# A change to a kernel

A Trainium2 kernel in Tile for eight cores. Each change is traced through the code before it is run; then its result is given, and at the end why.

## The inputs

From the reference program:

~~~python
D_MODEL = 1024
BATCH = 1
SEQ = 512
DEPTH = 1
GDN_HEADS = 8
GDN_HEAD_DIM = 128
GDN_WIDTH = GDN_HEADS * GDN_HEAD_DIM
GDN_CONV = 4
GDN_CHUNK = 64
SC_WIDTH = D_MODEL
SC_CONV = 3
N_EXPERTS = 32
TOP_K = 4
D_FF = D_MODEL
SWIGLU_LIMIT = 7.0
SWIGLU_ALPHA = 1.702
MOE_BLOCK = 128
NORM_EPS = 1e-6
IN_SPLITS = (3 * GDN_WIDTH, GDN_WIDTH, GDN_HEADS, GDN_HEADS, SC_WIDTH, SC_WIDTH, SC_WIDTH, D_MODEL, D_MODEL)
D_IN = 4 * GDN_WIDTH + 2 * GDN_HEADS + 3 * SC_WIDTH + 2 * D_MODEL
kernel_name = 'hybrid_gdn_shortconv_moe_block'
_drawn_inputs = setup_float32
def setup_float32(seed: int = 0) -> dict:
    key = jax.random.key(0)
    ks = jax.random.split(key, 20)
    f32 = jnp.float32
    L = DEPTH
    def nrm(k, shape, fan_in):
        return jax.random.normal(k, shape, f32) * (fan_in ** -0.5)
    def gain(k, shape):
        return 1.0 + 0.02 * jax.random.normal(k, shape, f32)
    def small(k, shape):
        return 0.01 * jax.random.normal(k, shape, f32)
    dt = jnp.exp(jax.random.uniform(ks[6], (L, GDN_HEADS), f32, math.log(1e-3), math.log(1e-1)))
    return {
        'x': jax.random.normal(ks[0], (BATCH, SEQ, D_MODEL), f32),
        'norm_mix_g': gain(ks[1], (L, D_MODEL)),
        'w_in': nrm(ks[2], (L, D_MODEL, D_IN), D_MODEL),
        'gdn_conv_w': nrm(ks[3], (L, GDN_CONV, 3 * GDN_WIDTH), GDN_CONV),
        'gdn_A_log': jnp.log(jax.random.uniform(ks[4], (L, GDN_HEADS), f32, 1.0, 16.0)),
        'gdn_dt_bias': dt + jnp.log(-jnp.expm1(-dt)),
        'gdn_norm_g': gain(ks[5], (L, GDN_HEAD_DIM)),
        'w_o_gdn': nrm(ks[7], (L, GDN_WIDTH, D_MODEL), GDN_WIDTH),
        'sconv_w': nrm(ks[8], (L, SC_CONV, SC_WIDTH), SC_CONV),
        'w_o_sconv': nrm(ks[9], (L, SC_WIDTH, D_MODEL), SC_WIDTH),
        'w_mix_out': nrm(ks[10], (L, D_MODEL, D_MODEL), D_MODEL),
        'norm_ffn_g': gain(ks[11], (L, D_MODEL)),
        'w_router': nrm(ks[12], (L, D_MODEL, N_EXPERTS), D_MODEL),
        'b_router': small(ks[13], (L, N_EXPERTS)),
        'w_gate_up': nrm(ks[14], (L, N_EXPERTS, D_MODEL, 2 * D_FF), D_MODEL),
        'b_gate_up': small(ks[15], (L, N_EXPERTS, 2 * D_FF)),
        'w_down': nrm(ks[16], (L, N_EXPERTS, D_FF, D_MODEL), D_FF),
        'b_down': small(ks[17], (L, N_EXPERTS, D_MODEL)),
        'norm_final_g': gain(ks[18], (D_MODEL,)),
    }
def setup_float32(seed=0):
    import zlib
    import numpy as np
    out = dict(_drawn_inputs(seed))
    spreads = {}
    factors = {'b_gate_up': 8.0, 'b_down': 8.0, 'norm_final_g': 2.911}
    for name, (base, spread) in spreads.items():
        noise = np.random.default_rng([zlib.crc32(name.encode()), seed]).standard_normal(out[name].shape)
        drawn = base * np.exp(spread * noise) if base else spread * noise
        out[name] = __import__('jax').numpy.asarray(drawn.astype(out[name].dtype))
    for name, factor in factors.items():
        out[name] = (out[name] * factor).astype(out[name].dtype)
    return out
def setup_inputs():
    return {k: jnp.asarray(v).astype(jnp.bfloat16) for k, v in setup_float32(0).items()}
~~~

## The kernel

This version passes the check below. Parts that the changes do not touch are left out, as marked.

~~~python
from contextlib import ExitStack
import concourse.bass as bass
import concourse.tile as tile
from concourse import mybir
AX = ("core_a", "core_b", "hbm")
F32 = mybir.dt.float32
F16 = mybir.dt.float16
BF = mybir.dt.bfloat16
I32 = mybir.dt.int32
ALU = mybir.AluOpType
ACTF = mybir.ActivationFunctionType
GROUPS = [list(range(8))]
CAP = 96
WIN = 64
N1 = 20
N2 = 8
DEP = mybir.DependencyInfo(mybir.DependencyClass.Sync, mybir.DependencyReason.DATA)
NWARM = 18
NEG = -30000.0
EPS = 1e-6
def input_shard_spec():
    return {
        "gdn_A_log": (None, AX),
        "gdn_dt_bias": (None, AX),
        "sconv_w": (None, None, AX),
        "w_o_gdn": (None, None, AX),
        "w_o_sconv": (None, None, AX),
        "w_gate_up": (None, AX, None, None),
        "b_gate_up": (None, AX, None),
        "w_down": (None, AX, None, None),
    }
def kernel(tc, ins, outs):
    nc = tc.nc
    V, A, P, T, SP = nc.vector, nc.scalar, nc.gpsimd, nc.tensor, nc.sync
    ET = mybir.EngineType
    x_d = ins["x"][0]
    w_in = ins["w_in"][0]
    out = outs[0][0]
    pid = nc.partition_id()
    with ExitStack() as st:
# ... lines 41 to 48 left out
        ps = st.enter_context(tc.psum_pool(name="ps", bufs=8))
        def bank(shape, dtype=F32, name="pb"):
            return ps.tile(shape, dtype, tag="bank", name=name)
        sco = per.tile([128, 2, 8, 512], F16, name="sco")
        scall, oall = sco[:, 0], sco[:, 1]
        mrgT = per.tile([128, 8, 64], F16, name="mrgT")
        xpk = per.tile([64, 2, 512], F16, name="xpk")
        wpk = per.tile([64, 32], F16, name="wpk")
        xall = [per.tile([128, 4, 512], F16, name=f"xall{n}") for n in range(2)]
        wall = per.tile([128, 4, 32], F16, name="wall")
        pall = sco[:, 0].bitcast(BF)
        fall = sco[:, 1].bitcast(BF)
        coll = st.enter_context(tc.collective(
            replica_groups=GROUPS, sems=10,
            shared_outs=[sco[:], mrgT[:], xall[0][:], xall[1][:], wall[:]]))
        st.enter_context(tc.manual_schedule(engines={ET.PE, ET.Activation, ET.DVE, ET.SP}))
        def xchg(i, dst, src, **kw):
            inc = coll.remote_dma_broadcast_einops(dst, src, remote_sem=coll.sems[i], **kw)
            coll.wait_inc(coll.sems[i], inc, acquire=[dst])
        rows = cst.tile([32, 128], BF, name="rows")
        rows2 = cst.tile([64, 128], BF, name="rows2")
        warm = tmp.tile([128, 512], BF, name="warm", bufs=1)
# ... lines 71 to 73 left out
        for t in range(4):
            xt = mx.tile([128, 1024], BF, name=f"xin{t}", tag="xr", bufs=4)
            SP.dma_start(out=xt[:], in_=x_d[t * 128:(t + 1) * 128, :])
            xin.append(xt)
        dums = cst.tile([128, 1], F32, name="dums")
        V.memset(dums[:], 0.0)
        dumo = cst.tile([128, 1], F32, name="dumo")
        A.activation(dumo[:], dums[:], ACTF.Softplus)
        al = cst.tile([128, 2], BF, name="al")
        rowg = cst.tile([8, 128], BF, name="rowg")
        SP.dma_start(out=rowg[:], in_=ins["norm_mix_g"][0].rearrange("(k p) -> k p", p=128))
        offs = dict(q=0, k=1024, v=2048, z=3072, xs=4112, gb=5136, gc=6160, gA=7184, gB=8208)
        wb = {}
        def load_w(n):
            wb[n] = wp.tile([128, 8, 128], BF, name=f"w_{n}", tag="wblk", bufs=11)
            SP.dma_start(out=wb[n][:], in_=w_in[:, bass.ds(pid * 128 + offs[n], 128)].rearrange("(k p) c -> p k c", p=128))
        load_w("k")
        wab = wp.tile([128, 8, 2, 8], BF, name="wab")
        SP.dma_start(out=wab[:], in_=w_in[:, 4096:4112].rearrange("(k p) (s c) -> p k s c", p=128, s=2))
        SP.dma_start(out=rows[8:20], in_=ins["gdn_conv_w"][0].rearrange("j (b c) -> (j b) c", c=1024)[:, bass.ds(pid * 128, 128)])
        SP.dma_start(out=al[:, 0:1], in_=ins["gdn_A_log"][0:1, 0:1].to_broadcast([128, 1]))
        SP.dma_start(out=al[:, 1:2], in_=ins["gdn_dt_bias"][0:1, 0:1].to_broadcast([128, 1]))
        load_w("v")
        SP.dma_start(out=rows[20:23], in_=ins["sconv_w"][0])
        SP.dma_start(out=rows[23:24], in_=ins["gdn_norm_g"][0:1])
        SP.dma_start(out=rows[24:32], in_=ins["norm_ffn_g"][0].rearrange("(k p) -> k p", p=128))
        for n in ["q", "xs", "gc", "gb", "z", "gA", "gB"]:
            load_w(n)
        SP.dma_start(out=rows2[:], in_=ins["b_gate_up"][0].rearrange("e (m c) -> (e m) c", c=128))
        xown = per.tile([64, 1024], BF, name="xown")
        SP.dma_start(out=xown[:], in_=x_d[bass.ds(pid * 64, 64), :])
        wr = per.tile([128, 8, 32], BF, name="wr")
        SP.dma_start(out=wr[:], in_=ins["w_router"][0].rearrange("(k p) c -> p k c", p=128))
        brt = per.tile([64, 32], BF, name="brt")
        SP.dma_start(out=brt[:], in_=ins["b_router"][0:1].to_broadcast([64, 32]))
        wog = wp.tile([128, 8, 128], BF, name="wog")
        wos = wp.tile([128, 8, 128], BF, name="wos")
        SP.dma_start(out=wos[:], in_=ins["w_o_sconv"][0].rearrange("(k p) c -> p k c", p=128))
        SP.dma_start(out=wog[:], in_=ins["w_o_gdn"][0].rearrange("(k p) c -> p k c", p=128))
        g3 = per.tile([128, 512], BF, name="g3")
        bdn = per.tile([64, 512], BF, name="bdn")
        chunks, cdma = {}, []
        order = [(0, j) for j in range(8)]
        for e in range(4):
            order += [(e + 1, j) for j in range(8) if e < 3] + [(e, 8 + j) for j in range(4)]
        def load_chunk(pool, i, on=None):
            e, j = order[i]
            if j < 8:
                c = pool.tile([128, 2048], BF, name=f"wgu{e}_{j}", tag="wch")
                d = SP.dma_start(out=c[:], in_=ins["w_gate_up"][0, e, j * 128:(j + 1) * 128, :])
            else:
                c = pool.tile([128, 2, 1024], BF, name=f"wdn{e}_{j}", tag="wch")
                d = SP.dma_start(out=c[:], in_=ins["w_down"][0, e].rearrange("(k p) c -> p k c", p=128)[:, 2 * (j - 8):2 * (j - 8) + 2, :])
            chunks[(e, j)] = c
            cdma.append(d)
            gate(d, cdma[-4] if len(cdma) > 3 else None)
            gate(d, on)
        nload = [0]
        def load(n, on=None):
            for _ in range(n):
                i = nload[0]
                nload[0] += 1
                load_chunk(wch1 if i < N1 or (i - N1) % (N1 + N2) >= N2 else wch2[0], i, on)
        def gate(d, on):
            if on is not None:
                tc.add_manual_dep(d.ins, on.ins.name, DEP)
        def diag(dtype, name, n=128, val=1.0):
            t = cst.tile([n, n], dtype, name=name)
            P.memset(t[:], 0.0)
            P.affine_select(out=t[:], in_=t[:], compare_op=ALU.not_equal, fill=val, base=0,
                            pattern=[[-1, n]], channel_multiplier=1)
            return t
        idf = diag(F32, "idf")
        triu = cst.tile([128, 128], F32, name="triu")
        P.memset(triu[:], 1.0)
        P.affine_select(out=triu[:], in_=triu[:], compare_op=ALU.is_ge, fill=0.0, base=0,
                        pattern=[[1, 128]], channel_multiplier=-1)
        ioh = cst.tile([128, 2, WIN], F16, name="ioh")
        P.iota(ioh[:, 0], pattern=[[1, WIN]], base=1, channel_multiplier=0, allow_small_or_imprecise_dtypes=True)
        P.iota(ioh[:, 1], pattern=[[-1, WIN]], base=WIN, channel_multiplier=0, allow_small_or_imprecise_dtypes=True)
        pwc = cst.tile([128, 4, 4], F32, name="pwc")
        for i, v in enumerate([-0.5, -1.0, 0.5, 2.718281828459045]):
            V.memset(pwc[:, i], v)
        onesf = cst.tile([128, 128], F32, name="onesf")
        V.memset(onesf[:], 1.0)
        onesh = cst.tile([128, 128], BF, name="onesh")
        V.memset(onesh[:], 1.0)
        idh = cst.tile([128, 128], F16, name="idh")
        V.tensor_copy(idh[:], idf[:])
        idb = cst.tile([128, 128], BF, name="idb")
        V.tensor_copy(idb[:], idf[:])
        tris = cst.tile([128, 128], BF, name="tris")
        V.tensor_sub(tris[:], triu[:], idf[:])
        id4 = mx.tile([128, 4, 128], F16, name="id4")
        mT4 = mx.tile([128, 4, 128], BF, name="mT4", tag="c5")
        blk4 = mx.tile([128, 4, 128], F16, name="blk4", tag="c7")
        off4 = mx.tile([128, 4, 128], F16, name="off4", tag="c8")
# ... lines 171 to 174 left out
        V.tensor_scalar(mT4[:, 0], triu[:], -1.0, -NEG, op0=ALU.add, op1=ALU.mult)
        for t_, s_ in ((id4, idh[:]), (mT4, mT4[:, 0]), (blk4, blk4[:, 0]), (off4, off4[:, 0])):
            for c in range(0 if t_ is id4 else 1, 4):
                P.tensor_copy(t_[:, c], s_)
        wu_p = bank([128, 512], name="wu_p")
        for i in range(NWARM):
            T.matmul(wu_p[:], lhsT=warm[:, 0:128], rhs=warm[:], start=True, stop=True)
        g_p = bank([128, 8], BF, name="g_p")
        T.transpose(g_p[:], rowg[:], idb[:8, :8])
        gcol = cst.tile([128, 8], F32, name="gcol")
        colv = cst.tile([128, 32], F32, name="colv")
        rT_p = []
        def load_colv_pe():
            rT_p.append(bank([128, 32], BF, name="rT_p"))
            T.transpose(rT_p[0][:], rows[:], idb[:32, :32])
        dgs = {}
        def build_dg(eng, n, taps, col0, step):
            t = mx.tile([128, 4, 128], F16, name=f"dg_{n}", tag=dict(k="c2", v="c3", q="c4", s="c13")[n])
            for j in range(taps):
                eng.tensor_scalar(t[:, j], idh[:], colv[:, col0 + step * j:col0 + step * j + 1], None, op0=ALU.mult)
            dgs[n] = t
        def powr(dst, src, which):
            n = src.shape[1]
            P.tensor_tensor(dst, src, pwc[:src.shape[0], which, 0:n], op=ALU.pow)
        ssx = cst.tile([128, 4], F32, name="ssx")
        ssx2 = cst.tile([128, 1], F32, name="ssx2")
        rx = cst.tile([128, 4], F32, name="rx")
        dgx = mx.tile([128, 4, 128], F16, name="dgx", tag="c1")
        junk = mx.tile([128, 1024], BF, name="junk", tag="jA")
        junk2 = mx.tile([128, 1024], BF, name="junk2", tag="jB")
        xT = mx.tile([128, 8, 512], F16, name="xT")
        pv = V.partition_id()
        wabs = cst.tile([128, 8, 2], BF, name="wabs")
# ... lines 208 to 218 left out
        for t in range(4):
            V.tensor_scalar(dgx[:, t], idh[:], rx[:, t:t + 1], None, op0=ALU.mult)
        V.tensor_copy(wabs[:], wab[:, :, :, bass.ds(pv, 1)].rearrange("p k s o -> p k (s o)"))
        def warmup(n):
            wu = bank([128, 512], name="wu_p")
            for _ in range(n):
                T.matmul(wu[:], lhsT=warm[:, 0:128], rhs=warm[:], start=True, stop=True)
        for j in range(2):
            for kb in range(4):
                pt = bank([128, 2, 256], name="xT_p")
                for ki in range(2):
                    k = 2 * kb + ki
                    for ti in range(2):
                        T.matmul(pt[:, ki, ti * 128:(ti + 1) * 128], lhsT=xin[2 * j + ti][:, k * 128:(k + 1) * 128], rhs=dgx[:, 2 * j + ti], start=True, stop=True)
                k = 2 * kb
                A.activation(xT[:, k, j * 256:(j + 1) * 256], pt[:, 0], ACTF.Copy, scale=gcol[:, k:k + 1])
                V.tensor_scalar(xT[:, k + 1, j * 256:(j + 1) * 256], pt[:, 1], gcol[:, k + 1:k + 2], None, op0=ALU.mult)
        alf = cst.tile([128, 2], F32, name="alf")
        V.tensor_copy(alf[:], al[:])
        neA = cst.tile([128, 1], F32, name="neA")
        P.tensor_tensor(neA[:], pwc[:, 3, 0:1], alf[:, 0:1], op=ALU.pow)
        V.tensor_scalar(neA[:], neA[:], -1.0, None, op0=ALU.mult)
        def proj(n):
            p = bank([128, 512], name=f"p_{n}")
            for k in range(8):
                T.matmul(p[:], lhsT=wb[n][:, k], rhs=xT[:, k], start=(k == 0), stop=(k == 7))
            return p
        def conv(n, taps, src):
            p = bank([128, 512], name=f"c_{n}")
            for j in range(taps):
                T.matmul(p[:], lhsT=dgs[n][:, j], rhs=src[:, j:j + 512], start=(j == 0), stop=(j == taps - 1))
            return p
        def t4(name, tag=None, bufs=None):
            return mx.tile([128, 4, 128], F16, name=name, tag=tag or name, bufs=bufs)
        def pads(n, w):
            pr = mx.tile([128, 516], F16, name=f"pr_{n}", tag=f"pr_{n}")
            P.memset(pr[:, 0:w], 0.0)
            return pr
        prk, prv, prq, prs = pads("k", 3), pads("v", 3), pads("q", 3), pads("s", 2)
        warmup(6)
        ab_p = bank([128, 4, 2], name="ab_p")
        for c in range(4):
            for k in range(8):
                T.matmul(ab_p[:, c], lhsT=xT[:, k, c * 128:(c + 1) * 128], rhs=wabs[:, k], start=(k == 0), stop=(k == 7))
        spl = cst.tile([128, 4], F32, name="spl")
        A.activation(spl[:], ab_p[:, :, 0], ACTF.Softplus, bias=alf[:, 1:2])
        tb = cst.tile([128, 4], F32, name="tb")
# ... lines 266 to 268 left out
        gg = cst.tile([128, 4], F32, name="gg")
        V.tensor_scalar(gg[:], spl[:], neA[:], None, op0=ALU.mult)
        tgs = mx.tile([128, 4, 128], F32, name="tgs", tag="jB")
# ... lines 272 to 275 left out
        beta = cst.tile([128, 4], F32, name="beta")
        V.tensor_scalar(beta[:], tb[:], 0.5, 0.5, op0=ALU.mult, op1=ALU.add)
        A.activation(prk[:, 3:515], pk[:], ACTF.Copy)
        gc_p = bank([128, 4], name="gc_p")
        T.matmul(gc_p[:], lhsT=triu[:], rhs=gg[:], start=True, stop=True)
        gb_p = bank([128, 4, 128], name="gb_p")
        for c in range(4):
            T.matmul(gb_p[:, c], lhsT=onesf[:], rhs=tgs[:, c], start=True, stop=True)
        ngc = cst.tile([128, 4], F32, name="ngc")
        V.tensor_scalar(ngc[:], gc_p[:], -1.0, None, op0=ALU.mult)
        dT = mx.tile([128, 4, 128], F32, name="dT", tag="jA")
        V.tensor_add(dT[:], gb_p[:], mT4[:])
        ekd = cst.tile([128, 4], F32, name="ekd")
# ... lines 289 to 293 left out
        def silu2(n, cp):
            th = tmp.tile([128, 512], F16, name=f"th_{n}", tag="th", bufs=1)
            A.activation(th[:], cp[:], ACTF.Tanh, scale=0.5)
            s = mx.tile([128, 512], F16, name=f"s_{n}", tag=dict(k="c11", v="c12").get(n, f"s_{n}"))
            V.scalar_tensor_tensor(s[:], in0=th[:], scalar=1.0, in1=cp[:], op0=ALU.add, op1=ALU.mult)
            return s
        DT = t4("DT", "c6")
        egb = mx.tile([128, 4, 128], F16, name="egb")
# ... lines 302 to 307 left out
        sqk = tmp.tile([128, 512], BF, name="sqk", tag="sq", bufs=1)
        V.tensor_mul(sqk[:], kT[:], kT[:])
        ss_p = bank([128, 8], name="ss_p")
        def ssum(i, s):
            for c in range(4):
                T.matmul(ss_p[:, i * 4 + c:i * 4 + c + 1], lhsT=s[:, c * 128:(c + 1) * 128], rhs=onesh[:, 0:1], start=True, stop=True)
# ... lines 314 to 319 left out
        ka = cst.tile([128, 4], F32, name="ka")
        V.tensor_scalar(ka[:], ss_p[:, 0:4], 4 * EPS, None, op0=ALU.add)
        rk2 = cst.tile([128, 4], F32, name="rk2")
        V.reciprocal(rk2[:], ka[:])
        vs = cst.tile([128, 4], F32, name="vs")
        powr(vs[:], ka[:], 2)
        V.tensor_mul(rk2[:], rk2[:], beta[:])
        AT = t4("AT0", "c16")
        for c in range(4):
            V.scalar_tensor_tensor(AT[:, c], in0=kk_p[:, c], scalar=rk2[:, c:c + 1], in1=DTa[:, c], op0=ALU.mult, op1=ALU.mult)
        TT = t4("TT0", "TT", 2)
# ... lines 331 to 334 left out
        PT = t4("PT", "c15")
        V.tensor_mul(PT[:], kk_p[:], DTb[:])
        NT = t4("NT", "c14")
        P.tensor_tensor(NT[:], PT[:], off4[:], op=ALU.mult)
        wmix = []
        def load_wmix(k0, k1):
            for k in range(k0, k1):
                w_ = wp.tile([128, 1024], BF, name=f"wmix{k}", tag="wblk", bufs=11)
                d = SP.dma_start(out=w_[:], in_=ins["w_mix_out"][0][k * 128:(k + 1) * 128, :])
                cdma.append(d)
                gate(d, cdma[-4])
                wmix.append(w_)
# ... lines 347 to 350 left out
        def fill(n=1):
            for _ in range(n):
                if fills:
                    fills.pop(0)()
        fv = {}
        def fproj(n, fin):
            def step(i):
                def f():
                    if i == 0:
                        fv["p_" + n] = bank([128, 512], name=f"p_{n}")
                    for k in (2 * i, 2 * i + 1):
                        T.matmul(fv["p_" + n][:], lhsT=wb[n][:, k], rhs=xT[:, k], start=(k == 0), stop=(k == 7))
                    if i == 3:
                        fin(fv["p_" + n])
                return f
            for i in range(4):
                fills.append(step(i))
        def evac_to(n, func=None, scale=1.0):
            def fin(p):
                t = mx.tile([128, 512], F16, name=f"e_{n}", tag=dict(xs="zs", gb="c10").get(n, f"e_{n}"))
                fv[n + "_i"] = A.activation(t[:], p[:], func or ACTF.Copy, scale=scale)
                fv[n] = t
            return fin
        fproj("xs", evac_to("xs"))
        def fin_gc(p):
            V.tensor_mul(prs[:, 2:514], p[:], fv["xs"][:])
        fproj("gc", fin_gc)
        ghalf = cst.tile([128, 1], F32, name="ghalf")
        V.tensor_scalar(ghalf[:], colv[:, 23:24], 0.5, None, op0=ALU.mult)
        def f_xo():
            xo_p = bank([128, 8, 64], BF, name="xo_p")
            for k in range(8):
                T.transpose(xo_p[:, k], xown[:, k * 128:(k + 1) * 128], idb[:64, :64])
            A.activation(xoT[:], xo_p[:], ACTF.Copy)
        xoT = mx.tile([128, 8, 64], F32, name="xoT", tag="jB")
        fproj("gb", evac_to("gb"))
        build_dg(V, "s", 3, 20, 1)
        def f_conv():
            scp = conv("s", 3, prs)
            sc = mx.tile([128, 512], F16, name="sc", tag="sc")
            d = V.tensor_mul(sc[:], scp[:], fv["gb"][:])
            load(1, d)
            xchg(0, scall, sc[:], repeat="R p f -> S p R f")
        fills.append(f_conv)
        def fin_z(p):
            t = mx.tile([128, 512], F16, name="e_z", tag="c9")
            A.activation(t[:], p[:], ACTF.Tanh, scale=0.5)
            zs = mx.tile([128, 512], F16, name="zs", tag="zs")
            V.scalar_tensor_tensor(zs[:], in0=t[:], scalar=1.0, in1=p[:], op0=ALU.add, op1=ALU.mult)
            fv["zs"] = zs
# ... lines 401 to 404 left out
        def tr4(src, name):
            p = bank([128, 4, 128], F16, name=name)
            for c in range(4):
                T.transpose(p[:, c], src[:, c], idh[:])
            return p
        def mm4(lhs, rhs, name):
            p = bank([128, 4, 128], name=name)
            for c in range(4):
                T.matmul(p[:, c], lhsT=lhs[:, c], rhs=rhs[:, c], start=True, stop=True)
            return p
        def addmm(lhs, rhs, add, name):
            p = bank([128, 4, 128], name=name + "p")
            t = t4(name, name[:2], 2 if name[:2] == "TT" else None)
            for c in range(4):
                T.matmul(p[:, c], lhsT=lhs[:, c], rhs=rhs[:, c], start=True, stop=(c < 2))
                if c >= 2:
                    T.matmul(p[:, c], lhsT=idh[:], rhs=add[:, c], start=False, stop=True)
            V.tensor_add(t[:, 0:2], p[:, 0:2], add[:, 0:2])
            A.activation(t[:, 2:4], p[:, 2:4], ACTF.Copy)
            return t
# ... lines 425 to 433 left out
        egc = cst.tile([128, 4], F32, name="egc")
        egl = cst.tile([128, 4], F32, name="egl")
        for lv in range(4):
# ... lines 437 to 443 left out
            if prev is not None:
                TT = addmm(prev, TT, TT, f"TT{lv}")
# ... lines 446 to 461 left out
            elif lv == 2:
                R0 = mx.tile([128, 4, 2, 128], F16, name="R0", tag="xr", bufs=4)
                aqT = mx.tile([128, 4, 2, 128], F16, name="aqT", tag="xr", bufs=4)
# ... lines 465 to 474 left out
        sqq = tmp.tile([128, 512], BF, name="sqq", tag="sq", bufs=1)
# ... lines 476 to 481 left out
        TT = addmm(prev, TT, TT, "TT4")
        ssum(1, sqq)
        rqe = cst.tile([128, 4], F32, name="rqe")
# ... lines 485 to 490 left out
        M, MT = t4("M", "c15"), t4("MT", "c2")
# ... lines 492 to 494 left out
        def apply(lhs, R, name):
            Rn = mx.tile([128, 4, 2, 128], F16, name=name, tag="xr", bufs=4)
            for hh in range(2):
                p = bank([128, 2, 2, 128], name=f"{name}p{hh}")
                for c in range(2):
                    T.matmul(p[:, c], lhsT=lhs[:, 2 * hh + c], rhs=R[:, 2 * hh + c], start=True, stop=True)
                if hh == 0:
                    V.tensor_copy(Rn[:, 0:2], p[:])
                else:
                    A.activation(Rn[:, 2:4], p[:], ACTF.Copy)
            return Rn
# ... lines 506 to 509 left out
        IMT = t4("IMT", "c3")
# ... lines 511 to 513 left out
        GT = addmm(M2, IMT, IMT, "GT")
        fill(2)
        UW = apply(GT, R1, "UW")
# ... lines 517 to 520 left out
        S = [None]
        def s_evac(c, sp):
            s = mx.tile([128, 128], F16, name=f"S{c + 1}")
            A.activation(s[:], sp[:], ACTF.Copy)
            S.append(s)
# ... lines 526 to 537 left out
        trq = bank([128, 128], name="trq")
        T.matmul(trq[:], lhsT=UW[:, 3, 1], rhs=aqT[:, 3, 1], start=True, stop=True)
        for c in (1, 2):
            V.scalar_tensor_tensor(AcT[:, c], in0=idh[:], scalar=egl[:, c:c + 1], in1=trp[:, c - 1, 0], op0=ALU.mult, op1=ALU.subtract)
        V.tensor_sub(QeT[:, 1:3], qg[:, 1:3], trp[:, :, 1])
        V.tensor_sub(QeT[:, 3], qg[:, 3], trq[:])
        o_p = [bank([128, 2, 128], name=f"o_p{j}") for j in range(2)]
        oraw = t4("oraw", "c7")
        sso = cst.tile([128, 4], F32, name="sso")
        ro = cst.tile([128, 4], F32, name="ro")
        dgo = t4("dgo", "c8")
        oT = mx.tile([128, 512], F16, name="oT", tag="c14")
        def o_mm(c):
            d = o_p[c // 2][:, c % 2]
            T.matmul(d, lhsT=aqT[:, c, 1], rhs=UW[:, c, 0], start=True, stop=(c == 0))
            if c > 0:
                T.matmul(d, lhsT=QeT[:, c], rhs=S[c][:], start=False, stop=True)
        def o_stat(c):
            jo = tmp.tile([128, 128], F32, name="jo", tag="jo")
            d = o_p[c // 2][:, c % 2]
            A.activation(jo[:], d, ACTF.Square, accum_out=sso[:, c:c + 1])
            V.tensor_copy(oraw[:, c], d)
        def o_pow(j):
            s_ = slice(2 * j, 2 * j + 2)
            V.scalar_tensor_tensor(sso[:, s_], in0=sso[:, s_], scalar=1.0 / 128, in1=rqe[:, s_], op0=ALU.mult, op1=ALU.add)
            powr(ro[:, s_], sso[:, s_], 0)
        def o_dg(j):
            for c in (2 * j, 2 * j + 1):
                V.tensor_scalar(dgo[:, c], idh[:], ro[:, c:c + 1], None, op0=ALU.mult)
        def o_out(j):
            oT_p = bank([128, 2, 128], name="oT_p")
            for c in range(2):
                T.matmul(oT_p[:, c], lhsT=oraw[:, 2 * j + c], rhs=dgo[:, 2 * j + c], start=True, stop=True)
            f_ = slice(256 * j, 256 * j + 256)
            d = V.scalar_tensor_tensor(oT[:, f_], in0=oT_p[:].rearrange("p c i -> p (c i)"), scalar=ghalf[:], in1=fv["zs"][:, f_], op0=ALU.mult, op1=ALU.mult)
            xchg(1 + j, oall[:, :, f_], oT[:, f_], repeat="R p f -> S p R f")
            if j == 1:
                load(3, d)
        def s_step(c):
            sp = bank([128, 128], name=f"S_p{c}")
            T.matmul(sp[:], lhsT=aqT[:, c, 0], rhs=UW[:, c, 0], start=True, stop=False)
            T.matmul(sp[:], lhsT=AcT[:, c], rhs=S[c][:], start=False, stop=True)
            s_evac(c, sp)
        o_mm(0)
# ... lines 582 to 601 left out
        wrf = mx.tile([128, 8, 32], F32, name="wrf", tag="xr", bufs=4)
        wrs = mx.tile([128, 8, 2, 32], F16, name="wrs", tag="c9")
# ... lines 604 to 606 left out
        m4 = cst.tile([64, 8], F32, name="m4")
        V.memset(m4[:], 3.0e38)
        def pos8(m):
            return 2 * (m % 4) + m // 4
        g2d = mx.tile([128, 8, 128], F16, name="g2d", tag="jA")
        for k in range(8):
            V.tensor_scalar(g2d[:, k], idh[:], colv[:, 24 + k:25 + k], None, op0=ALU.mult)
        fill(99)
        rT2_p = bank([128, 64], BF, name="rT2_p")
        T.transpose(rT2_p[:], rows2[:], idb[:64, :64])
        bcol = cst.tile([128, 64], F32, name="bcol")
# ... lines 618 to 621 left out
        mB = mx.tile([128, 512], F32, name="mB", tag="xr", bufs=4)
        V.scalar_tensor_tensor(mB[:], in0=fv["gB"][:], scalar=1.0, in1=yb_p[:], op0=ALU.add, op1=ALU.mult)
        mA = mx.tile([128, 512], F32, name="mA", tag="xr", bufs=4)
        mrg = mx.tile([128, 512], F16, name="mrg", tag="c10")
        for j in range(2):
            f_ = slice(256 * j, 256 * j + 256)
            ya_p = bank([128, 256], name="ya_p")
            for k in range(8):
                T.matmul(ya_p[:], lhsT=wog[:, k], rhs=oall[:, k, f_], start=(k == 0), stop=(k == 7))
            V.scalar_tensor_tensor(mA[:, f_], in0=fv["gA"][:, f_], scalar=1.0, in1=ya_p[:], op0=ALU.add, op1=ALU.mult)
            d = V.tensor_add(mrg[:, f_], mA[:, f_], mB[:, f_])
        xchg(3, mrgT[:], mrg[:].rearrange("p (s f) -> p s f", s=8), rearrange="R p S f -> S p R f")
        load(4, d)
# ... lines 635 to 638 left out
        hT = per.tile([128, 4, 2, 64], F32, name="hT")
        hTs = [mx.tile([128, 4, 2, 64], F16, name=f"hTs{i}", tag=f"c{12 + i}") for i in range(2)]
        for dst in (hTs[0], hT):
            for a in range(2):
                V.scalar_tensor_tensor(dst[:, :, a], in0=hp[:, 4 * a:4 * a + 4], scalar=0.5, in1=xoT[:, 4 * a:4 * a + 4], op0=ALU.mult, op1=ALU.add)
        hi, lo = (t[:].rearrange("p k a t -> p (k a) t") for t in hTs)
        sqh = mx.tile([128, 8, 64], F16, name="sqh", tag="c11")
        A.activation(sqh[:], hi, ACTF.Square)
        xps = []
        for n in range(2):
            xp = bank([64, 4, 128], name=f"xp{n}")
            for k in range(4):
                T.matmul(xp[:, k], lhsT=hi[:, pos8(4 * n + k)], rhs=g2d[:, 4 * n + k], start=True, stop=True)
            xps.append(xp)
        ssh_p = bank([64, 1], name="ssh_p")
        for k in range(8):
            T.matmul(ssh_p[:], lhsT=sqh[:, k], rhs=onesh[:, 0:1], start=(k == 0), stop=(k == 7))
        ssh = cst.tile([64, 1], F32, name="ssh")
        V.tensor_scalar(ssh[:], ssh_p[:], 1.0 / 1024, EPS, op0=ALU.mult, op1=ALU.add)
        r2 = cst.tile([64, 1], F32, name="r2")
        powr(r2[:], ssh[:], 0)
        V.tensor_sub(lo, hT[:].rearrange("p k a t -> p (k a) t"), hi)
        lg_p = bank([64, 32], name="lg_p")
        for k in range(8):
            for i in range(2):
                T.matmul(lg_p[:], lhsT=hi[:, pos8(k)], rhs=wrs[:, k, i], start=(k == 0 and i == 0), stop=False)
        for k in range(8):
            T.matmul(lg_p[:], lhsT=lo[:, pos8(k)], rhs=wrs[:, k, 0], start=False, stop=(k == 7))
        lg = cst.tile([64, 32], F32, name="lg")
        V.scalar_tensor_tensor(lg[:], in0=lg_p[:], scalar=r2[:], in1=brt[:], op0=ALU.mult, op1=ALU.add)
        for n in range(2):
            A.activation(xpk[:, n].rearrange("p (k d) -> p k d", k=4), xps[n][:], ACTF.Copy, scale=r2[:])
        xsz = dict(repeat="R (q p) f -> S (R p) q f", sizes=dict(q=4, p=16))
        xchg(4, xall[0][:], xpk[:, 0], **xsz)
        m8 = cst.tile([64, 8], F32, name="m8")
        V.max(m8[:], lg[:])
        nm = cst.tile([64, 1], F32, name="nm")
        V.tensor_scalar(nm[:], m8[:, 0:1], -1.0, None, op0=ALU.mult)
        ex = cst.tile([64, 32], F32, name="ex")
        A.activation(ex[:], lg[:], ACTF.Exp, bias=nm[:])
        V.tensor_copy(m4[:, 0:4], m8[:, 0:4])
        mr = cst.tile([64, 32], F32, name="mr")
        V.match_replace(mr[:], m4[:], lg[:], -3.0e38)
        msk = cst.tile([64, 32], F32, name="msk")
        V.tensor_tensor(msk[:], mr[:], lg[:], op=ALU.not_equal)
        em = cst.tile([64, 32], F32, name="em")
        sm = cst.tile([64, 1], F32, name="sm")
        V.scalar_tensor_tensor(em[:], in0=msk[:], scalar=1.0, in1=ex[:], op0=ALU.mult, op1=ALU.mult, accum_out=sm[:])
        rs = cst.tile([64, 1], F32, name="rs")
        V.reciprocal(rs[:], sm[:])
        V.tensor_scalar(wpk[:], em[:], rs[:], None, op0=ALU.mult)
        wpk2 = cst.tile([64, 64], F16, name="wpk2")
        wT = cst.tile([64, 2, 64], F16, name="wT")
        V.memset(wT[:], 0.0)
        xchg(5, wall[:], wpk[:], **xsz)
        xchg(9, xall[1][:], xpk[:, 1], **xsz)
        for j in range(2):
            V.tensor_copy(wpk2[:, 32 * j:32 * j + 32], wpk[:])
        warmup(9)
        wT_p = bank([64, 64], F16, name="wT_p")
        T.transpose(wT_p[:], wpk2[:], idh[:64, :64])
        A.activation(wT[0:32, 0], wT_p[0:32], ACTF.Copy)
        A.activation(wT[32:64, 1], wT_p[32:64], ACTF.Copy)
        g1.close()
        mx = st.enter_context(tc.sbuf_pool(name="mx2", bufs=1, reuse_waits="tile"))
        wch2.append(st.enter_context(tc.sbuf_pool(name="wch2", bufs=N2, reuse_waits="tile")))
        part = mx.tile([128, 4, 1024], BF, name="part")
        fin = mx.tile([128, 512], BF, name="fin")
        jh = mx.tile([128, 512], BF, name="jh")
        pair = mx.tile([128, 128], F32, name="pair")
        wl = cst.tile([128, 4, 4], F32, name="wl")
        mine = wall[:, :, bass.ds(pv * 4, 4)]
        mk = cst.tile([128, 16], BF, name="mk")
# ... lines 712 to 714 left out
        rk_p = bank([128, 16], name="rk_p")
        T.matmul(rk_p[:], lhsT=tris[:], rhs=mk[:], start=True, stop=False)
        mk4 = mk[:].rearrange("p (h a e) -> p h a e", h=2, a=2)
        T.matmul(rk_p[:].rearrange("p (h a e) -> p h a e", h=2, a=2)[:, :, 1], lhsT=onesh[:], rhs=mk4[:, :, 0], start=False, stop=True)
        ct_p = bank([128, 2, 4], name="ct_p")
        for a in range(2):
            T.matmul(ct_p[:], lhsT=onesh[:], rhs=mk4[:, :, a], start=(a == 0), stop=(a == 1))
        pos = cst.tile([128, 16], F32, name="pos")
        V.scalar_tensor_tensor(pos[:], in0=rk_p[:], scalar=1.0, in1=mk[:], op0=ALU.add, op1=ALU.mult)
        sel = mx.tile([128, 4, 4, WIN], F16, name="sel")
        for q in range(4):
            V.tensor_tensor(sel[:, q], ioh[:, q // 2].unsqueeze(1).to_broadcast([128, 4, WIN]), pos[:, q * 4:q * 4 + 4].unsqueeze(2).to_broadcast([128, 4, WIN]), op=ALU.is_equal)
        xg = mx.tile([128, 8, 4, CAP], F16, name="xg")
        for kg in range(2):
            xp_ = [bank([128, 4, CAP], name="xg_p") for _ in range(4)]
            for q in range(4):
                for w0, w1 in ((0, WIN),) if q < 2 else ((CAP - WIN, WIN), (WIN, CAP)) if q == 2 else ((CAP - WIN, CAP),):
                    if q < 2:
                        rh = sel[:, q]
                    else:
                        rh = sel[:, q, :, w0 - (CAP - WIN):w1 - (CAP - WIN)]
                    for k in range(4):
                        T.matmul(xp_[k][:, :, w0:w1], lhsT=xall[kg][:, q, k * 128:(k + 1) * 128], rhs=rh, start=(q == 0), stop=(q == 3))
            for k in range(4):
                if k % 2 == 0:
                    A.activation(xg[:, 4 * kg + k], xp_[k][:], ACTF.Copy)
                else:
                    V.tensor_copy(xg[:, 4 * kg + k], xp_[k][:])
        cnt = mx.tile([128, 2, 4], F32, name="cnt")
        V.tensor_copy(cnt[:], ct_p[:])
        full = mx.tile([128, 4], F32, name="full")
        hmax = mx.tile([128, 4], F32, name="hmax")
        fulli = mx.tile([128, 4], I32, name="fulli")
        fmax = mx.tile([128, 1], I32, name="fmax")
        wsp = mx.tile([128, 4, 4], F32, name="wsp")
        wmn = mx.tile([128, 4, 4], F32, name="wmn")
# ... lines 751 to 759 left out
        swT = mx.tile([128, 2, 4, 128], BF, name="swT")
        sws = {}
        def build_sw(e):
            if e % 2 == 0:
                sws[e // 2] = mx.tile([128, 4, 2, WIN], BF, name="sw", tag="sw", bufs=2)
            for q in range(4):
                V.tensor_scalar(sws[e // 2][:, q, e % 2], ioh[:, q // 2], pos[:, q * 4 + e:q * 4 + e + 1], wmn[:, q, e:e + 1], op0=ALU.is_equal, op1=ALU.mult)
        def build_swT(p):
            sp = bank([128, 4, 128], BF, name="swT_p")
            for q in range(4):
                T.transpose(sp[:, q], sws[p][:, q].rearrange("p e s -> p (e s)"), idb[:])
            A.activation(swT[:, p], sp[:], ACTF.Copy)
        yv = mx.tile([128, 2, 2, 1024], BF, name="yv")
        hid = {}
        def gate_up(e, hf):
            if hf == 0:
                hid[e] = mx.tile([128, 8, 2 * WIN], F16, name="hid", tag="hid", bufs=2)
            gp = bank([128, 4, CAP], name="gp")
            up = bank([128, 4, CAP], name="up")
            for (dst, base) in ((gp, 0), (up, 1024)):
                for m in range(4):
                    c0 = base + (hf * 4 + m) * 128
                    for k in range(8):
                        T.matmul(dst[:, m], lhsT=chunks[(e, k)][:, c0:c0 + 128], rhs=xg[:, k, e], start=(k == 0), stop=(k == 7))
            ga = mx.tile([128, 4, CAP], F16, name="ga", tag="ga", bufs=2)
            ua = mx.tile([128, 4, CAP], F16, name="ua", tag="ua", bufs=2)
            for m in range(4):
                b0 = e * 16 + hf * 4 + m
                V.tensor_scalar(ga[:, m], gp[:, m], bcol[:, b0:b0 + 1], 7.0, op0=ALU.add, op1=ALU.min)
            ht = mx.tile([128, 4, CAP], F16, name="ht", tag="ht", bufs=2)
            A.activation(ht[:], ga[:], ACTF.Tanh, scale=0.851)
            for m in range(4):
                b0 = e * 16 + hf * 4 + m
                A.activation(ua[:, m], up[:, m], ACTF.Identity, bias=bcol[:, b0 + 8:b0 + 9])
            V.tensor_scalar(ua[:], ua[:], 7.0, -7.0, op0=ALU.min, op1=ALU.max)
            V.scalar_tensor_tensor(ga[:], in0=ua[:], scalar=1.0, in1=ga[:], op0=ALU.add, op1=ALU.mult)
            for a in range(2):
                w_ = slice(a * (CAP - WIN), a * (CAP - WIN) + WIN)
                V.scalar_tensor_tensor(hid[e][:, hf * 4:hf * 4 + 4, a * WIN:(a + 1) * WIN], in0=ht[:, :, w_], scalar=1.0, in1=ga[:, :, w_], op0=ALU.add, op1=ALU.mult)
        def down(e):
            i, p = e % 2, e // 2
            for n in range(2):
                f_ = slice(n * 512, (n + 1) * 512)
                yp = bank([128, 512], name="yp")
                for k in range(8):
                    T.matmul(yp[:], lhsT=hid[e][:, k], rhs=chunks[(e, 8 + k // 2)][:, k % 2, f_], start=(k == 0), stop=(k == 7))
                for a in range(2):
                    A.activation(yv[64 * i:64 * i + 64, p, a, f_], yp[64 * a:64 * a + 64], ACTF.Copy, scale=0.5)
        def combine(n, p):
            f_ = slice(512 * n, 512 * n + 512)
            for q in range(4):
                cp = bank([128, 512], name="cp")
                pe_add = p == 1 and q % 2 == 1
                T.matmul(cp[:], lhsT=swT[:, p, q], rhs=yv[:, p, q // 2, f_], start=True, stop=not pe_add)
                if pe_add:
                    T.matmul(cp[:], lhsT=idb[:], rhs=part[:, q, f_], start=False, stop=True)
                if q % 2 == 1:
                    A.activation(part[:, q, f_], cp[:], ACTF.Copy)
                elif p == 1:
                    V.tensor_add(part[:, q, f_], cp[:], part[:, q, f_])
                else:
                    V.tensor_copy(part[:, q, f_], cp[:])
        class Spill:
            def __init__(self):
                def buf(pool, name, shape, dtype):
                    return pool.tile(shape, dtype, name=name, tag="wch")
                self.w = [buf(wch1, f"sp_w{j}", [128, 2048], BF) for j in range(8)]
                self.hid = [buf(wch2[0], f"sp_hid{j}", [128, 4, 512], F16) for j in range(2)]
                self.x = [buf(wch2[0], f"sp_x{j}", [128, 4, 512], F16) for j in range(2)]
                self.ga, self.ua, self.ht = (buf(wch2[0], f"sp_{n}", [128, 4, 512], F16) for n in ("ga", "ua", "ht"))
                for k in range(8):
                    xp = bank([128, 4, 128], name="xg_p")
                    for q in range(4):
                        T.matmul(xp[:, q], lhsT=xall[k // 4][:, q, k % 4 * 128:(k % 4 + 1) * 128], rhs=idh[:], start=True, stop=True)
                    A.activation(self.x[k // 4][:, k % 4], xp[:].rearrange("p q t -> p (q t)"), ACTF.Copy)
            def run(self, e):
                w = self.w
                for j in range(8):
                    SP.dma_start(out=w[j][:], in_=ins["w_gate_up"][0, e, j * 128:(j + 1) * 128, :])
                for hf in range(2):
                    for m in range(4):
                        for up in range(2):
                            c0 = 1024 * up + (hf * 4 + m) * 128
                            b0 = e * 16 + 8 * up + hf * 4 + m
                            gp = bank([128, 512], name="gp")
                            for k in range(8):
                                T.matmul(gp[:], lhsT=w[k][:, c0:c0 + 128], rhs=self.x[k // 4][:, k % 4], start=(k == 0), stop=(k == 7))
                            if up:
                                A.activation(self.ua[:, m], gp[:], ACTF.Identity, bias=bcol[:, b0:b0 + 1])
                            else:
                                V.tensor_scalar(self.ga[:, m], gp[:], bcol[:, b0:b0 + 1], 7.0, op0=ALU.add, op1=ALU.min)
                    A.activation(self.ht[:], self.ga[:], ACTF.Tanh, scale=0.851)
                    P.tensor_scalar(self.ua[:], self.ua[:], 7.0, -7.0, op0=ALU.min, op1=ALU.max)
                    P.tensor_scalar(self.ua[:], self.ua[:], 1.0, None, op0=ALU.add)
                    P.tensor_scalar(self.ht[:], self.ht[:], 1.0, None, op0=ALU.add)
                    P.tensor_tensor(self.ga[:], self.ga[:], self.ua[:], op=ALU.mult)
                    P.tensor_tensor(self.hid[hf][:], self.ht[:], self.ga[:], op=ALU.mult)
                wd = [w[j][:].rearrange("p (k c) -> p k c", k=2) for j in range(4)]
                for j in range(4):
                    SP.dma_start(out=wd[j], in_=ins["w_down"][0, e].rearrange("(k p) c -> p k c", p=128)[:, 2 * j:2 * j + 2, :])
                for q in range(4):
                    for n in range(2):
                        f_ = slice(n * 512, (n + 1) * 512)
                        yp = bank([128, 512], name="yp")
                        for k in range(8):
                            T.matmul(yp[:], lhsT=self.hid[k // 4][:, k % 4, q * 128:(q + 1) * 128], rhs=wd[k // 2][:, k % 2, f_], start=(k == 0), stop=(k == 7))
                        V.scalar_tensor_tensor(part[:, q, f_], in0=yp[:], scalar=wsp[:, q, e:e + 1], in1=part[:, q, f_], op0=ALU.mult, op1=ALU.add)
        V.memset(pair[:], 0.0)
        for a in range(2):
            for b in range(2):
                V.tensor_copy(pair[64 * a:64 * a + 64, 64 * b:64 * b + 64], idf[64 * a:64 * a + 64, 64 * a:64 * a + 64])
        gate_up(0, 0)
        build_sw(0)
        gate_up(0, 1)
        build_sw(1)
        gate_up(1, 0)
        build_sw(2)
        build_swT(0)
        down(0)
        gate_up(1, 1)
        build_sw(3)
        gate_up(2, 0)
        build_swT(1)
        down(1)
        gate_up(2, 1)
        for n in range(2):
            combine(n, 0)
        gate_up(3, 0)
        down(2)
        with tc.If(nc.values_load(fmax[0:1, 0:1], min_val=0, max_val=1) > 0):
            spill = Spill()
            for e in range(4):
                with tc.If(nc.values_load(fulli[0:1, e:e + 1], min_val=0, max_val=1) > 0):
                    spill.run(e)
        gate_up(3, 1)
        fp = bank([128, 512], name="fp")
        T.matmul(fp[:], lhsT=wT[:].rearrange("p a t -> p (a t)"), rhs=bdn[:], start=True, stop=False)
        for k in range(4):
            T.matmul(fp[:, k * 128:(k + 1) * 128], lhsT=hT[:, k].rearrange("p a t -> p (a t)"), rhs=idf[:], start=False, stop=False)
        down(3)
        for n in range(2):
            combine(n, 1)
            xchg(6 + n, pall[64 * n:64 * n + 64], part[:, :, 512 * n:512 * n + 512], rearrange="R (S p) q f -> S (q p) R f", sizes=dict(p=16))
        warmup(4)
        for r in range(8):
            T.matmul(fp[:], lhsT=idb[:], rhs=pall[:, r], start=False, stop=(r == 7))
        ssf = cst.tile([128, 1], F32, name="ssf")
        A.activation(jh[:], fp[:], ACTF.Square, accum_out=ssf[:])
        ssf_p = bank([128, 1], name="ssf_p")
        T.matmul(ssf_p[:], lhsT=pair[:], rhs=ssf[:], start=True, stop=True)
        V.tensor_scalar(ssf[:], ssf_p[:], 1.0 / 1024, EPS, op0=ALU.mult, op1=ALU.add)
        r3 = cst.tile([128, 1], F32, name="r3")
        powr(r3[:], ssf[:], 0)
        V.scalar_tensor_tensor(fin[:], in0=fp[:], scalar=r3[:], in1=g3[:], op0=ALU.mult, op1=ALU.mult)
        xchg(8, fall, fin[:], repeat="R p f -> S p R f")
        ov = out.rearrange("(r p) (a f) -> a p r f", p=64, a=2)
        for a in range(2):
            (SP if a == 0 else A).dma_start(out=ov[a], in_=fall[64 * a:64 * a + 64])
~~~

## The check

Each version is built for the chip and then run in the instruction-level simulator with its race detector on. The run must end, and the outputs must be finite and agree with the reference within bounds. A version can fail by a data race, a semaphore race, a deadlock, NaN or inf, wrong values, a read of memory that it has not written, or a refusal by the build. The simulator fills memory that was never written with NaN and refuses most reads of bytes that still belong to an earlier tile. Tile gives a tile its slot at its first write; tiles of one tag take their slots in the order in which the code first writes them, while other ready work may be reordered; a deadlock over slots is found when the kernel is built. The race detector takes semaphore waits and drains, with what follows from them, as order. Queue order serves between TensorE's matmuls and transposes, except in the row-tile case below; on another engine it does not order a compute instruction's write after an earlier compute instruction's read, whatever the distance. It also counts as data races, when nothing orders them, two engines on one PSUM bank and 32-partition quadrant, reads included; two matmuls from different row tiles of one tiling mode into one bank and quadrant; and two Pool instructions in which different Q7 cores both read or both write the same 16 partitions, the cores being counted from each operand's start partition. A wait on an engine's compute instruction covers its earlier compute instructions. Most reads of SBUF or PSUM bytes last written under another tensor's name are refused, padding included.

## Change 1, to the kernel above

~~~diff
--- before.py
+++ after.py
@@ -122,8 +122,8 @@
                 c = pool.tile([128, 2048], BF, name=f"wgu{e}_{j}", tag="wch")
                 d = SP.dma_start(out=c[:], in_=ins["w_gate_up"][0, e, j * 128:(j + 1) * 128, :])
             else:
-                c = pool.tile([128, 2, 1024], BF, name=f"wdn{e}_{j}", tag="wch")
-                d = SP.dma_start(out=c[:], in_=ins["w_down"][0, e].rearrange("(k p) c -> p k c", p=128)[:, 2 * (j - 8):2 * (j - 8) + 2, :])
+                c = pool.tile([128, 4, 512], BF, name=f"wdn{e}_{j}", tag="wch")
+                d = SP.dma_start(out=c[:], in_=ins["w_down"][0, e].rearrange("(a k p) (n c) -> n a p k c", p=128, n=2, a=2)[(j - 8) // 2, j % 2])
             chunks[(e, j)] = c
             cdma.append(d)
             gate(d, cdma[-4] if len(cdma) > 3 else None)
@@ -694,11 +694,7 @@
         xchg(9, xall[1][:], xpk[:, 1], **xsz)
         for j in range(2):
             V.tensor_copy(wpk2[:, 32 * j:32 * j + 32], wpk[:])
-        warmup(9)
-        wT_p = bank([64, 64], F16, name="wT_p")
-        T.transpose(wT_p[:], wpk2[:], idh[:64, :64])
-        A.activation(wT[0:32, 0], wT_p[0:32], ACTF.Copy)
-        A.activation(wT[32:64, 1], wT_p[32:64], ACTF.Copy)
+        warmup(7)
         g1.close()
         mx = st.enter_context(tc.sbuf_pool(name="mx2", bufs=1, reuse_waits="tile"))
         wch2.append(st.enter_context(tc.sbuf_pool(name="wch2", bufs=N2, reuse_waits="tile")))
@@ -724,6 +720,10 @@
         sel = mx.tile([128, 4, 4, WIN], F16, name="sel")
         for q in range(4):
             V.tensor_tensor(sel[:, q], ioh[:, q // 2].unsqueeze(1).to_broadcast([128, 4, WIN]), pos[:, q * 4:q * 4 + 4].unsqueeze(2).to_broadcast([128, 4, WIN]), op=ALU.is_equal)
+        wT_p = bank([64, 64], F16, name="wT_p")
+        T.transpose(wT_p[:], wpk2[:], idh[:64, :64])
+        A.activation(wT[0:32, 0], wT_p[0:32], ACTF.Copy)
+        A.activation(wT[32:64, 1], wT_p[32:64], ACTF.Copy)
         xg = mx.tile([128, 8, 4, CAP], F16, name="xg")
         for kg in range(2):
             xp_ = [bank([128, 4, CAP], name="xg_p") for _ in range(4)]
@@ -802,7 +802,7 @@
                 f_ = slice(n * 512, (n + 1) * 512)
                 yp = bank([128, 512], name="yp")
                 for k in range(8):
-                    T.matmul(yp[:], lhsT=hid[e][:, k], rhs=chunks[(e, 8 + k // 2)][:, k % 2, f_], start=(k == 0), stop=(k == 7))
+                    T.matmul(yp[:], lhsT=hid[e][:, k], rhs=chunks[(e, 8 + 2 * n + k // 4)][:, k % 4], start=(k == 0), stop=(k == 7))
                 for a in range(2):
                     A.activation(yv[64 * i:64 * i + 64, p, a, f_], yp[64 * a:64 * a + 64], ACTF.Copy, scale=0.5)
         def combine(n, p):
@@ -827,11 +827,16 @@
                 self.hid = [buf(wch2[0], f"sp_hid{j}", [128, 4, 512], F16) for j in range(2)]
                 self.x = [buf(wch2[0], f"sp_x{j}", [128, 4, 512], F16) for j in range(2)]
                 self.ga, self.ua, self.ht = (buf(wch2[0], f"sp_{n}", [128, 4, 512], F16) for n in ("ga", "ua", "ht"))
+                self.pb = [bank([128, 512], name="sp_p") for _ in range(4)]
+                self.n = 0
                 for k in range(8):
-                    xp = bank([128, 4, 128], name="xg_p")
+                    xp = self.acc()
                     for q in range(4):
-                        T.matmul(xp[:, q], lhsT=xall[k // 4][:, q, k % 4 * 128:(k % 4 + 1) * 128], rhs=idh[:], start=True, stop=True)
-                    A.activation(self.x[k // 4][:, k % 4], xp[:].rearrange("p q t -> p (q t)"), ACTF.Copy)
+                        T.matmul(xp[:, q * 128:(q + 1) * 128], lhsT=xall[k // 4][:, q, k % 4 * 128:(k % 4 + 1) * 128], rhs=idh[:], start=True, stop=True)
+                    A.activation(self.x[k // 4][:, k % 4], xp[:], ACTF.Copy)
+            def acc(self):
+                self.n += 1
+                return self.pb[self.n % 4]
             def run(self, e):
                 w = self.w
                 for j in range(8):
@@ -841,7 +846,7 @@
                         for up in range(2):
                             c0 = 1024 * up + (hf * 4 + m) * 128
                             b0 = e * 16 + 8 * up + hf * 4 + m
-                            gp = bank([128, 512], name="gp")
+                            gp = self.acc()
                             for k in range(8):
                                 T.matmul(gp[:], lhsT=w[k][:, c0:c0 + 128], rhs=self.x[k // 4][:, k % 4], start=(k == 0), stop=(k == 7))
                             if up:
@@ -860,7 +865,7 @@
                 for q in range(4):
                     for n in range(2):
                         f_ = slice(n * 512, (n + 1) * 512)
-                        yp = bank([128, 512], name="yp")
+                        yp = self.acc()
                         for k in range(8):
                             T.matmul(yp[:], lhsT=self.hid[k // 4][:, k % 4, q * 128:(q + 1) * 128], rhs=wd[k // 2][:, k % 2, f_], start=(k == 0), stop=(k == 7))
                         V.scalar_tensor_tensor(part[:, q, f_], in0=yp[:], scalar=wsp[:, q, e:e + 1], in1=part[:, q, f_], op0=ALU.mult, op1=ALU.add)
@@ -869,33 +874,33 @@
             for b in range(2):
                 V.tensor_copy(pair[64 * a:64 * a + 64, 64 * b:64 * b + 64], idf[64 * a:64 * a + 64, 64 * a:64 * a + 64])
         gate_up(0, 0)
+        gate_up(0, 1)
+        gate_up(1, 0)
         build_sw(0)
-        gate_up(0, 1)
         build_sw(1)
-        gate_up(1, 0)
-        build_sw(2)
-        build_swT(0)
         down(0)
         gate_up(1, 1)
+        build_swT(0)
+        gate_up(2, 0)
+        build_sw(2)
         build_sw(3)
-        gate_up(2, 0)
-        build_swT(1)
         down(1)
         gate_up(2, 1)
+        build_swT(1)
         for n in range(2):
             combine(n, 0)
         gate_up(3, 0)
+        gate_up(3, 1)
         down(2)
+        fp = bank([128, 512], name="fp")
+        T.matmul(fp[:], lhsT=wT[:].rearrange("p a t -> p (a t)"), rhs=bdn[:], start=True, stop=False)
+        for k in range(4):
+            T.matmul(fp[:, k * 128:(k + 1) * 128], lhsT=hT[:, k].rearrange("p a t -> p (a t)"), rhs=idf[:], start=False, stop=False)
         with tc.If(nc.values_load(fmax[0:1, 0:1], min_val=0, max_val=1) > 0):
             spill = Spill()
             for e in range(4):
                 with tc.If(nc.values_load(fulli[0:1, e:e + 1], min_val=0, max_val=1) > 0):
                     spill.run(e)
-        gate_up(3, 1)
-        fp = bank([128, 512], name="fp")
-        T.matmul(fp[:], lhsT=wT[:].rearrange("p a t -> p (a t)"), rhs=bdn[:], start=True, stop=False)
-        for k in range(4):
-            T.matmul(fp[:, k * 128:(k + 1) * 128], lhsT=hT[:, k].rearrange("p a t -> p (a t)"), rhs=idf[:], start=False, stop=False)
         down(3)
         for n in range(2):
             combine(n, 1)
~~~

### Trace

1. The diff, hunk by hunk.
 - `load_chunk`: the w_down chunk becomes `[128, 4, 512]`, with a new DRAM view; tag `wch`.
 - After `xchg(9, …)`: `warmup(9)` becomes `warmup(7)`, and the `wT_p` transpose with its two ACT copies is removed.
 - After `sel`: the same four lines come back; one PSUM bank, `wT`.
 - `down`: rhs becomes `chunks[(e, 8 + 2 * n + k // 4)][:, k % 4]`.
 - `Spill`: four fixed banks `self.pb` handed out by `acc()`, replacing a fresh bank per product in three places.
 - Main sequence: `build_sw` and `build_swT` move, `gate_up(3, 1)` goes before `down(2)`, and the `fp` seed matmuls go before the `tc.If`.

2. Chunk shape and view. Bytes per partition are 4·512·2 = 4096, equal to the old 2·1024·2 and to the `[128, 2048]` gate-up chunk, so the slot size is unchanged. The source is `"(a k p) (n c) -> n a p k c"` with a=2, p=128, n=2, so k = 1024/(2·128) = 4 and c = 512. Indexing `[(j - 8) // 2, j % 2]` gives j=8: n=0,a=0; j=9: n=0,a=1; j=10: n=1,a=0; j=11: n=1,a=1. What remains is `p k c`, matching the tile. The last dim is contiguous in 1 KiB runs and partitions come from dim 0 of the tile.

3. Does `down` read it the same way? For n=0, k=0: chunk 8, row block 0, which is DRAM rows 0–127, columns 0–511. For n=0, k=5: chunk 9, `k % 4` = 1, so a=1,k=1, rows (4+1)·128 = 640, the block that `hid[e][:, 5]` needs. For n=1, k=7: chunk 11, index 3, rows 896–1023, columns 512–1023. Every (n, k) meets its own block. The spill keeps its own DMA with `(k p) c` and its own `wd` view with `k // 2, k % 2`, so it is untouched by the new layout.

4. Chunk slots under the new order. `order` gives gu0 = 0–7, gu1 = 8–15, wdn0 = 16–19, gu2 = 20–27, wdn1 = 28–31, gu3 = 32–39, wdn2 = 40–43, wdn3 = 44–47. With N1=20, N2=8, indices 0–19 and 28–47 use `wch1`; 20–27 use `wch2`. So 28–47 need the 20 slots of gu0, gu1 and wdn0. Could a consumer stand before a release that its load needs? wdn1 is read in `down(1)`; gu0 ends with `gate_up(0, 1)`, earlier. gu3 is read from `gate_up(3, 0)`; gu1 ends with `gate_up(1, 1)`, earlier. wdn2 is read in `down(2)`, after gu1. wdn3 is read in `down(3)`, after gu1 and wdn0. No cycle. Most `load` calls are on left-out lines, and the diff shows none of them altered.

5. Spill slots. At the `If`, the old order had gu3 (8) and wdn3 (4) live in `wch1`, leaving 8 for `sp_w`. Now `gate_up(3, 1)` is already issued, so only wdn3 (4) is live and 16 slots can come free. In `wch2`, gu2 ends with `gate_up(2, 1)` and the spill takes 2+2+3 = 7 of 8.

6. Tags with two buffers. `hid[2]` is first written in `gate_up(2, 0)` and needs `hid[0]`, last read in `down(0)`: earlier. `hid[3]` in `gate_up(3, 0)` needs `hid[1]`, read in `down(1)`: earlier. Does `gate_up(3, 1)` before `down(2)` need a third? No, it writes `hid[3]` again, with `hid[2]` in the other slot. `ga`, `ua`, `ht` are finished within each call. `sw` has two tiles for two buffers.

7. Moved weight builders. `build_sw(0)` and `build_sw(1)` write both e halves of `sws[0]` before `build_swT(0)`, which follows `gate_up(1, 1)`. `build_sw(2)`, `build_sw(3)` precede `build_swT(1)`, which follows `gate_up(2, 1)`. `combine(n, 0)` reads `swT[:, 0]` and `yv[:, 0]`; the latter is filled by `down(0)` (partitions 0–63) and `down(1)` (64–127), both earlier. `combine(n, 1)` comes after `down(2)`, `down(3)` and `build_swT(1)`. No read precedes its write. Those writes still feed ACT, DVE and PE through tracked tiles, which Tile orders.

8. The moved `wT` block. `wpk2`, `wT` and `idh` are in `cst`, not among the tiles that the closed group supplies as `mx`; `wpk2` is fully written by the two `V.tensor_copy` lines. `V.memset(wT[:], 0.0)` still precedes the ACT copies. Transpose output is F16 from F16, unit step, 64 columns, even. Banks there: `ct_p` stays live until the `cnt` copy, `wT_p` is freed by ACT, and four `xg_p` follow: six at most with `rk_p` already read by `pos`. For kg=1 four more are needed; the kg=0 copies stand earlier in ACT and DVE order. Nothing waits on a later instruction. The shorter `warmup` writes only its own unread bank.

9. Spill banks. `acc()` increments first, so handed-out indices are 1, 2, 3, 0, 1… The 8 transposed blocks use each bank twice, so all four are written in `__init__`, before `run`. In the x loop four start matmuls fill columns 0–511 and ACT reads the whole `xp[:]`: 512 columns, the shape of `self.x[..][:, k % 4]`. Reuse of a bank four products later is PE write after ACT or DVE read on the same tile; Tile tracks it. Two engines in one bank at once? The skill's PSUM page makes that a collision even at different addresses, but the read and the next write overlap in bytes, so a dependency exists.

10. A held bank across nested Ifs: is there a shortage? Before the `If`, `fp` holds one and `down(2)`'s two `yp` are freed by ACT; four more fit in 8. After it, `down(3)`, `combine` and `warmup` take further banks while `fp` stays live; `fp` was already held through more than 8 later allocations before, with all those lines unchanged, so slots come from those that are free, not by fixed rotation. A pb bank reused after the `If` must wait for accessors in the inner blocks; Tile emits that wait.

11. `fp` earlier. Its seed reads `wT`, `bdn`, `hT`, `idf`. `wT` is complete by step 8; `hT` is written long before; `bdn` is loaded on a left-out line. Could spill matmuls damage the open sum? The Trainium skill says `first_mm` clears bits only in its own bank, and pb banks are other live tiles. The `start=False` matmuls on column slices find bits set by the first full 512-column matmul. The last group member is still `r == 7`.

12. Semaphores: `coll.sems` indices and `xchg` calls are unchanged in number and order. `part` is still written by `combine(·, 0)`, then the spill, then `combine(·, 1)`.

13. Weighing. No fault was found. The riskiest new access is the set of pb banks living across nested Ifs beside the open `fp` group; it closes on `return self.pb[self.n % 4]` over four live tiles, with `fp` in a fifth. The new w_down indexing closes by step 3. The forecast is a pass, the residue being the conditional release of PSUM slots.

Verdict before the run: it passes the check (chance of passing: 87 in 100).

### Result

The version passed the check.

## Why change 1 passed

A near version deadlocked:

~~~text
concourse.bass_interp.DeadlockException: Deadlock detected!
Tile xg_p_2177 (needed by I-2161, BassTileConditionalBlock from kernel.py::894) is waiting for a slot of tag 'bank' of pool 'ps' (bufs=8); only 1 of that tag's slots is held (by fp_2141), but this control-flow block can't start until as many are free as its body uses.
If the tiles on a line above must be live at the same time, raise bufs= for their tag or give some of them another tag.
Core 0, ins I-3342, InstMatmult from kernel.py::805 deadlocked waiting for instruction I-2161, BassTileConditionalBlock from kernel.py::894 to start in instruction I-3342
[cut]
~~~

From that version to this one:

~~~diff
--- before.py
+++ after.py
@@ -828,9 +828,14 @@
                 self.x = [buf(wch2[0], f"sp_x{j}", [128, 4, 512], F16) for j in range(2)]
                 self.ga, self.ua, self.ht = (buf(wch2[0], f"sp_{n}", [128, 4, 512], F16) for n in ("ga", "ua", "ht"))
+                self.pb = [bank([128, 512], name="sp_p") for _ in range(4)]
+                self.n = 0
                 for k in range(8):
-                    xp = bank([128, 4, 128], name="xg_p")
+                    xp = self.acc()
                     for q in range(4):
-                        T.matmul(xp[:, q], lhsT=xall[k // 4][:, q, k % 4 * 128:(k % 4 + 1) * 128], rhs=idh[:], start=True, stop=True)
-                    A.activation(self.x[k // 4][:, k % 4], xp[:].rearrange("p q t -> p (q t)"), ACTF.Copy)
+                        T.matmul(xp[:, q * 128:(q + 1) * 128], lhsT=xall[k // 4][:, q, k % 4 * 128:(k % 4 + 1) * 128], rhs=idh[:], start=True, stop=True)
+                    A.activation(self.x[k // 4][:, k % 4], xp[:], ACTF.Copy)
+            def acc(self):
+                self.n += 1
+                return self.pb[self.n % 4]
             def run(self, e):
                 w = self.w
@@ -842,5 +847,5 @@
                             c0 = 1024 * up + (hf * 4 + m) * 128
                             b0 = e * 16 + 8 * up + hf * 4 + m
-                            gp = bank([128, 512], name="gp")
+                            gp = self.acc()
                             for k in range(8):
                                 T.matmul(gp[:], lhsT=w[k][:, c0:c0 + 128], rhs=self.x[k // 4][:, k % 4], start=(k == 0), stop=(k == 7))
@@ -861,5 +866,5 @@
                     for n in range(2):
                         f_ = slice(n * 512, (n + 1) * 512)
-                        yp = bank([128, 512], name="yp")
+                        yp = self.acc()
                         for k in range(8):
                             T.matmul(yp[:], lhsT=self.hid[k // 4][:, k % 4, q * 128:(q + 1) * 128], rhs=wd[k // 2][:, k % 2, f_], start=(k == 0), stop=(k == 7))
~~~

The risky place is the move that puts `fp = bank([128, 512], name="fp")` and its open accumulation before `with tc.If(...)`. `fp` stays live through the `If` until the final reads, so one of the 8 slots of tag `bank` is taken while the spill block waits to start.

The near version shows the cost. Its spill still called `bank(...)` for every product, in `xp`, `gp` and `yp`. The message says the block "can't start until as many are free as its body uses", that only one slot was held, by `fp_2141`, and that `xg_p_2177`, a tile of the spill, was waiting. With 7 of 8 free the block still could not start, so its body was counted as needing more than 7, likely all 8. The matmul I-3342 then waited for the block; likely it is one in `down(3)`, and `fp` is released only after later work.

In this version `self.pb = [bank([128, 512], name="sp_p") for _ in range(4)]` caps the body at four bank tiles, and `return self.pb[self.n % 4]` reuses them. One held plus four needed fits in 8. The block-start rule comes from the message, not from a skill page. In the kernel before the change, `fp` was allocated after the `If`, so it held no slot while the block started.

On a chip. No chip run of this version is shown, and a pass in the simulator leaves that open.

The trace in hindsight. The forecast was right. Step 10 decided it: `fp` holds one slot and "four more fit in 8". It did not state the rule in the message, that a conditional block "can't start until as many are free as its body uses", and it did not say that the old per-product tiles would have blocked.

Step 10 is right that "`fp` was already held through more than 8 later allocations before": after `fp` the old code makes 12 banks, two in `down(3)`, eight in the two combines, one in `warmup(4)` and one for `ssf_p`. None of them was inside the `If`, so that count shows that slots come from those that are free, but not that the block could start.

Steps 4 and 11 rested partly on left-out `load` calls and the `bdn` load; the pass settles both in the simulator.

To carry over. When a tile is moved so that it stays live across a Tile `If`, count its slot together with all the slots of that tag that the tiles allocated in the block's body use, because the block starts only when that many are free.
